# A change to a kernel

A Trainium2 kernel in raw Bass. Each change is traced through the code before it is run; then its result is given, and at the end why.

## The inputs

From the reference program:

~~~python
D_MODEL = 1024
BATCH = 1
SEQ = 512
DEPTH = 1
DEC_BATCH = 8
DEC_SEQ = 8
PAST_LEN = 4096
PAGE_SIZE = 128
H_M = 4
DH_M = D_MODEL // (2 * H_M)
W_M = H_M * DH_M
H_F = 8
DH_F = D_MODEL // (2 * H_F)
W_F = H_F * DH_F
D_MIX = W_M + W_F
N_IN = 4 * W_M + 2 * H_M + 3 * W_F + H_F
D_FF = -(-8 * D_MODEL // (3 * 256)) * 256
CHUNK = 128
Q_BLOCK = 128
FOX_F_BIAS = 4.0
EPS = 1e-6
kernel_name = 'hymba_mlstm_fox_decode_step'
_drawn_inputs = setup_inputs
def setup_inputs(seed: int = 0) -> dict:
    key = jax.random.key(seed)
    ks = jax.random.split(key, 24)
    n_pages = PAST_LEN // PAGE_SIZE
    n_pool = (DEC_BATCH * n_pages * 5) // 4
    nrm = lambda kk, shape, s=1.0: s * jax.random.normal(kk, shape, jnp.float32)
    return {
        'x_prompt': nrm(ks[0], (BATCH, SEQ, D_MODEL)),
        'x_sample': nrm(ks[1], (DEC_BATCH, DEC_SEQ, D_MODEL)),
        'cache_fox_k': nrm(ks[2], (DEPTH, n_pool, PAGE_SIZE, H_F, DH_F)),
        'cache_fox_v': nrm(ks[3], (DEPTH, n_pool, PAGE_SIZE, H_F, DH_F)),
        'cache_fox_logf': jax.nn.log_sigmoid(nrm(ks[4], (DEPTH, n_pool, PAGE_SIZE, H_F)) + FOX_F_BIAS),
        'page_table': jax.random.permutation(ks[5], n_pool)[: DEC_BATCH * n_pages].reshape(DEC_BATCH, n_pages).astype(jnp.int32),
        'state_mlstm_C': nrm(ks[6], (DEPTH, DEC_BATCH, H_M, DH_M, DH_M), 0.5),
        'state_mlstm_n': nrm(ks[7], (DEPTH, DEC_BATCH, H_M, DH_M), 0.5),
        'state_mlstm_m': nrm(ks[8], (DEPTH, DEC_BATCH, H_M)),
        'norm_mix_g': 1.0 + nrm(ks[9], (DEPTH, D_MODEL), 0.01),
        'w_in': nrm(ks[10], (DEPTH, D_MODEL, N_IN), D_MODEL ** -0.5),
        'b_m_igate': nrm(ks[11], (DEPTH, H_M), 0.1),
        'b_m_fgate': jnp.linspace(3.0, 6.0, H_M)[None, :] + nrm(ks[12], (DEPTH, H_M), 0.1),
        'b_f_fgate': FOX_F_BIAS + nrm(ks[13], (DEPTH, H_F), 0.1),
        'mlstm_head_g': 1.0 + nrm(ks[14], (DEPTH, W_M), 0.01),
        'w_out': nrm(ks[15], (DEPTH, D_MIX, D_MODEL), D_MIX ** -0.5),
        'norm_ffn_g': 1.0 + nrm(ks[16], (DEPTH, D_MODEL), 0.01),
        'w_gate': nrm(ks[17], (DEPTH, D_MODEL, D_FF), D_MODEL ** -0.5),
        'w_up': nrm(ks[18], (DEPTH, D_MODEL, D_FF), D_MODEL ** -0.5),
        'w_down': nrm(ks[19], (DEPTH, D_FF, D_MODEL), D_FF ** -0.5),
        'norm_final_g': 1.0 + nrm(ks[20], (D_MODEL,), 0.01),
    }
def setup_inputs(seed=0):
    import zlib
    import numpy as np
    out = dict(_drawn_inputs(seed))
    spreads = {}
    factors = {'cache_fox_logf': 3.644,
     'norm_mix_g': 2.931,
     'mlstm_head_g': 8.0,
     'norm_ffn_g': 8.0,
     'norm_final_g': 5.872}
    for name, (base, spread) in spreads.items():
        noise = np.random.default_rng([zlib.crc32(name.encode()), seed]).standard_normal(out[name].shape)
        drawn = base * np.exp(spread * noise) if base else spread * noise
        out[name] = jnp.asarray(drawn.astype(out[name].dtype))
    for name, factor in factors.items():
        out[name] = (out[name] * factor).astype(out[name].dtype)
    return out
~~~

## The kernel

This version passes the check below. Parts that the changes do not touch are left out, as marked.

~~~python
from contextlib import ExitStack
import numpy as np
import concourse.bass as bass
from concourse import mybir
F32 = mybir.dt.float32
F32R = mybir.dt.float32r
I32 = mybir.dt.int32
ALU = mybir.AluOpType
ACT = mybir.ActivationFunctionType
AX = mybir.AxisListType
P = 128
D = 1024
KT = D // P
SEQ, DB, DS = 512, 8, 8
NS = DB * DS
T = SEQ + NS
TH = T // 2
ST = SEQ // P
HM, DM = 4, 128
HF, DF = 8, 64
NJ = HF // 2
DFF = 2816
FT = DFF // P
PAGES, PAGE = 32, 128
PC = 4
NCH = PAGES // PC
CH = NCH + 1
PAST = PAGES * PAGE
EPS = 1e-6
NEG = -1e30
ROWS_F, ROWS_FF = 32, 64
GR = ROWS_FF + HF
QM, KM, VM, OM, QF, KF, VF = 0, 4, 8, 12, 16, 20, 24
NT_IN = 28
WT = KT * P
WSLOT = 2 * WT
ROUNDS = (12, 10)
U0_OUT = NT_IN
U0_FF = NT_IN + KT
H_AT, X_AT, W_AT = 0, 2 * KT * T, 3 * KT * T
PT_AT = W_AT + 6 * WT
ROWS_AT = PT_AT + NT_IN * T
ACT_AT = W_AT + 6 * WSLOT
STAGE_AT = ACT_AT + 2 * ROUNDS[0] * T
ARENA = STAGE_AT + 2 * T + 448
HALF, OTHER_HALF = range(0, PC // 2), range(PC // 2, PC)
K_AHEAD = 2
OUT_EARLY = 7
def constants():
# ... lines 50 to 55 left out
    block = np.zeros((P, DB))
    block[:NS] = s6 // DS == np.arange(DB)[None, :]
    new_mask = np.full((P, DB, NS), NEG)
    for b in range(DB):
# ... lines 60 to 83 left out
WIDE_COLS = 3 * P + NS + DB + DB * NS + 2 * P + NS + 2 * HM - 1
ROW_COLS = HM * P + HF * P + NS + 2 * T
def build(nc, A):
    ctx = ExitStack()
    with ctx:
        def sb(name, shape, dt=F32):
            return ctx.enter_context(nc.sbuf_tensor(name, shape, dt))
        def sem(name):
            return ctx.enter_context(nc.semaphore(name))
        PS = ctx.enter_context(nc.psum_tensor("PS", [P, 8, 512], F32))
# ... lines 94 to 148 left out
        at = [0]
        def take(words):
            at[0] += words
            assert at[0] <= ARENA, at[0]
            return arena[:, at[0] - words:at[0]]
        def rounded(name, words):
            at[0] += words
            assert at[0] <= ARENA, at[0]
            return nc.alloc_sbuf_tensor_at(name, [P, words], F32R, offset=base + 4 * (at[0] - words))[:, :]
        at[0] = H_AT
        h_hi = rounded("h_hi", KT * T).rearrange("p (k t) -> p k t", k=KT)
        h_lo = rounded("h_lo", KT * T).rearrange("p (k t) -> p k t", k=KT)
        at[0] = H_AT
        y = take(KT * T).rearrange("p (k t) -> p k t", k=KT)
# ... lines 163 to 165 left out
        at[0] = W_AT
        w_raw_in = [take(WT) for _ in range(2)]
        w_hi_in = [rounded(f"w_hi_in{i}", WT) for i in range(2)]
        w_lo_in = [rounded(f"w_lo_in{i}", WT) for i in range(2)]
        assert at[0] == PT_AT
        PT = take(NT_IN * T).rearrange("p (n t) -> p n t", n=NT_IN)
# ... lines 172 to 226 left out
        at[0] = W_AT
        w_raw = [take(WSLOT) for _ in range(2)]
        w_hi = [rounded(f"w_hi{i}", WSLOT) for i in range(2)]
        w_lo = [rounded(f"w_lo{i}", WSLOT) for i in range(2)]
        assert at[0] == ACT_AT
        act_hi = rounded("act_hi", ROUNDS[0] * T).rearrange("p (n t) -> p n t", n=ROUNDS[0])
        act_lo = rounded("act_lo", ROUNDS[0] * T).rearrange("p (n t) -> p n t", n=ROUNDS[0])
        stage = take(2 * T).rearrange("p (a t) -> p a t", a=2)
        bscr = nc.dram_tensor("bias_scratch", [DB, HF, PAST], F32, kind="Internal").ap()
        names = """wide_in const_in x_in0 x_in1 x_in2 x_in3 x_again small_in state_in idx_in lg_in w_in0 w_in1
# ... lines 237 to 239 left out
            gate_evac gate_step gate_act rows_ready rows_act wg_used page_step page_sum page_done
            unit_done gate_done tile_evac silu_done act_ready act_hi_done act_done wh_ready wl_ready nh_ready nhi_ready mixed sig_ready qk_scaled new_copied
            nat_done nat_out_v nat_out_s cat_done cat_evac newb_ready
            mb_done mb_evac wm_ready nq_ready vw_ready gated mg_ready me_ready ms_done mst_ready mnd_done mint_done num_out hn_ready
# ... lines 244 to 248 left out
        S = {n: sem(n) for n in names}
# ... lines 250 to 256 left out
        def pair(b):
            return PS[:, b:b + 2, 0:TH]
        def halves(ap):
            return ap.rearrange("p (a t) -> p a t", a=2)
        def stepped(ap, offset, dims):
            return bass.AP(ap.tensor, ap.offset + offset, [ap.ap[0], *dims])
        def hold_here(eng):
            eng.sem_inc(S["passed"], 1)
        def pages(eng, ring, sems, cache, b, c, part=range(PC)):
            hold_here(eng)
            slot = c % 4
            for g in part:
                pg = eng.value_load(ptab[0:1, bass.ds(b * PAGES + c * PC + g, 1)], min_val=0,
                                    max_val=A["npool"] - 1)
                dst = ring[slot][:, g]
                if cache is A["K"]:
                    dst = dst.rearrange("p j k -> p (j k)")
                eng.dma_start(dst, cache[bass.ds(pg, 1), :, :].rearrange("a p n -> p (a n)"))\
                   .then_inc(sems[slot], 16)
        blk = ctx.enter_context(nc.Block())
        @blk.sync
        def _(sp):
# ... lines 279 to 287 left out
            sp.dma_start(nst[:, :, :], A["n"]).then_inc(S["small_in"], 16)
            def stream(slots, src, n, words, u0, then=lambda: None):
                def load(i, s):
                    v = i * 2 + (u0 + s - 1)
                    if not (isinstance(i, int) and v < 1):
                        sp.wait_ge(S["wl_ready"], v)
                    a = src[i * 2 + s] if isinstance(i, int) else \
                        src[bass.ds(i * 2 + s, 1), :, :].rearrange("a p n -> p (a n)")
                    sp.dma_start(slots[s][:, 0:words], a).then_inc(w_in[s], 16)
                for s in range(2):
                    load(0, s)
                then()
                with sp.Fori(1, n // 2) as i:
                    for s in range(2):
                        load(i, s)
            stream(w_raw_in, A["win"], NT_IN, WT, 0)
            sp.wait_ge(S["unit_done"], NT_IN)
            sp.dma_start(ctm[:, :, :, :], A["C"]).then_inc(S["state_in"], 16)
            def load_keys(b, c):
                if c >= 4:
                    sp.wait_ge(S["sc_done"], b * CH + c - 3)
                elif not (isinstance(b, int) and b == 0):
                    sp.wait_ge(S["sc_done"], (b - 1) * CH + c + 5)
                pages(sp, kring, k_in, A["K"], b, c, HALF if isinstance(b, int) and b == 0 else range(PC))
            def load_bias(b, par, wait):
                if wait:
                    sp.wait_ge(S["sc_evac"], (b - 1) * CH)
                for h in range(HF):
                    src = bass.AP(bscr.tensor, b * (HF * PAST) + h * PAST, [[0, DS], [1, PAST]])
                    sp.dma_start(bias[par][h * DS:(h + 1) * DS, :], src).then_inc(bias_in[par], 16)
# ... lines 318 to 322 left out
            sp.wait_ge(S["mmix"], HM)
            load_bias(0, 0, False)
            load_bias(1, 1, False)
            sp.wait_ge(S["fo_done"], HF * ST)
            sp.wait_ge(S["fo_evac"], HF)
# ... lines 328 to 331 left out
            def batch(b, next_par):
                for c in range(NCH):
                    load_keys(b, c)
                    if c == 3 and next_par is not None:
                        load_bias(b + 1, next_par, True)
            batch(1, 0)
# ... lines 338 to 340 left out
            batch(DB - 2, 1)
            batch(DB - 1, None)
            for c in range(NCH):
                sp.wait_ge(S["pv_done"], (DB - 1) * CH + c - 3 if c >= 4 else (DB - 2) * CH + c + 5)
# ... lines 345 to 347 left out
            def x_again():
                sp.wait_ge(S["mixed"], KT)
                sp.dma_start(xT[:, :, :], A["x"]).then_inc(S["x_again"], 16)
            stream(w_raw, A["wout"], KT, WT, U0_OUT, x_again)
            u0 = U0_FF
            for r, n in enumerate(ROUNDS):
                stream(w_raw, A[f"wgu{r}"], n, 2 * WT, u0)
                stream(w_raw, A[f"wdown{r}"], KT, n * P, u0 + n)
                u0 += n + KT
            for kt in range(KT):
# ... lines 358 to 361 left out
        def _(pool):
# ... lines 363 to 366 left out
            pool.wait_ge(S["idx_in"], 16)
            def split_low(i, s, raw, hi, lo, words, u0):
                u = i * 2 + (u0 + s)
                pool.wait_ge(S["wh_ready"], u + 1)
                nc.gpsimd.tensor_tensor(lo[s][:, 0:words], raw[s][:, 0:words], hi[s][:, 0:words].bitcast(F32),
                                        ALU.subtract).then_inc(S["wl_ready"], 1)
            def split_lows(n, raw, hi, lo, words, u0, first=0):
                with pool.Fori(first, n // 2) as i:
                    for s in range(2):
                        split_low(i, s, raw, hi, lo, words, u0)
            for s in range(2):
                split_low(0, s, w_raw_in, w_hi_in, w_lo_in, WT, 0)
            pool.wait_ge(S["nh_ready"], KT)
            for half in range(2):
                nc.gpsimd.indirect_dma_start(
                    lg[:, half, :, :].rearrange("p h k -> p (h k)"), None, A["logf"],
                    bass.IndirectOffsetOnAxis(ap=pidx[:, half:half + 1], axis=0)).then_inc(S["lg_in"], 16)
            split_lows(NT_IN, w_raw_in, w_hi_in, w_lo_in, WT, 0, first=1)
            pool.wait_ge(S["page_done"], 1)
            for b in range(DB):
# ... lines 387 to 399 left out
            for h in range(HM):
                if h:
                    pool.wait_ge(S["ct_done"], 2 * h)
                p.tensor_scalar(wm[0:NS, :], block_of[0:NS, :], cat[0:NS, ST, h:h + 1], None, ALU.mult)\
                    .then_inc(S["wm_ready"], 1)
                pool.wait_ge(S["wm_ready"], h + 1)
# ... lines 406 to 422 left out
            def first_keys(c):
                if c >= 4:
                    pool.wait_ge(S["sc_done"], c - 3)
                pages(pool, kring, k_first, A["K"], 0, c, OTHER_HALF)
# ... lines 427 to 432 left out
            def queries(b, par):
                if not (isinstance(b, int) and b < 2):
                    pool.wait_ge(S["sc_done"], (b - 1) * CH)
                for p2 in range(2):
                    rows = slice(p2 * DF, p2 * DF + DF)
                    dst = stepped(qbd[rows, par, :, :], p2 * DS, [[NS + 2 * DS, NJ], [1, DS]])
                    nc.gpsimd.tensor_copy(dst, qf_new[rows, :, bass.ds(b * DS, DS)]).then_inc(S["q_ready"], 1)
# ... lines 440 to 447 left out
            def batch(b, par):
                for c in range(NCH):
                    if c >= 4:
                        pool.wait_ge(S["pv_done"], b * CH + c - 3)
                    elif not (isinstance(b, int) and b == 0):
                        pool.wait_ge(S["pv_done"], (b - 1) * CH + c + 5)
                    pages(pool, vring, v_in, A["V"], b, c, HALF if isinstance(b, int) and b == DB - 1 else range(PC))
                    if c == 2 and par is not None:
                        queries(b + 2, par)
            batch(0, 0)
            batch(1, 1)
            with pool.Fori(1, DB // 2 - 1) as i:
                batch(2 * i, 0)
                batch(2 * i + 1, 1)
            batch(DB - 2, None)
            batch(DB - 1, None)
            split_lows(KT, w_raw, w_hi, w_lo, WT, U0_OUT)
            u0 = U0_FF
            for n in ROUNDS:
                split_lows(n, w_raw, w_hi, w_lo, 2 * WT, u0)
                split_lows(KT, w_raw, w_hi, w_lo, n * P, u0 + n)
                u0 += n + KT
        @blk.scalar
        def _(act):
            a = nc.scalar
            def root(n):
                act.wait_ge(S["sq_used"], KT * (n + 1))
                a.activation(halves(rb[:, :]), pair(4), ACT.Sqrt, bias=epsc[:, 0:1], scale=1.0 / D)\
                    .then_inc(S["root_done"], 1)
            act.wait_ge(S["zeroed"], 2)
            root(0)
            def split_high(u, s, raw, hi, words, first=False):
                act.wait_ge(w_in[s], (u - s) * 8 + 16)
                if not first:
                    act.wait_ge(S["unit_done"], u - 1)
                    act.wait_ge(S["wl_ready"], u - 1)
                a.copy(hi[s][:, 0:words], raw[s][:, 0:words]).then_inc(S["wh_ready"], 1)
            def normalised(n):
                for kt in range(KT):
                    act.wait_ge(S["nh_ready"], n * KT + kt + 1)
                    a.copy(h_hi[:, kt, :], sq[:, kt % 2, :]).then_inc(S["nhi_ready"], 1)
            split_high(0, 0, w_raw_in, w_hi_in, WT, True)
            split_high(1, 1, w_raw_in, w_hi_in, WT, True)
            normalised(0)
            act.wait_ge(S["gate_step"], 1)
            a.activation(ge, gu, ACT.Exp).then_inc(S["gate_act"], 1)
            act.wait_ge(S["gate_step"], 3)
            a.activation(gu, gu, ACT.Ln).then_inc(S["gate_act"], 1)
            def projected(i, ahead):
                for t in range(4):
                    u = i * 4 + t
                    if t < ahead:
                        split_high(u + 2, t % 2, w_raw_in, w_hi_in, WT)
                    act.wait_ge(S["unit_done"], u + 1)
                    dst = PT[:, bass.ds(u, 1), :].rearrange("p a (g t) -> p (a g) t", g=2)
                    a.copy(dst, pair(2 * t)).then_inc(S["tile_evac"], 1)
# ... lines 504 to 523 left out
            def head_rows(h):
                act.wait_ge(S["mb_done"], h + 1)
                if h >= 2:
                    act.wait_ge(S["hn_ready"], h - 1)
                a.activation(halves(nmb), pair(0), ACT.Copy, scale=-1.0).then_inc(S["mb_evac"], 1)
                a.copy(wib[:, h % 2, :], PS[:, 1, TH:TH + NS]).then_inc(S["mb_evac"], 1)
            def square_head(h):
                act.wait_ge(S["hn_ready"], h + 1)
                act.wait_ge(S["num_out"], h + 1)
                a.activation(hs[:, h, :], mixT[:, h, :], ACT.Square).then_inc(S["squared"], 1)
# ... lines 534 to 564 left out
            def fox_biases(h):
                act.wait_ge(S["fb_done"], h + 1)
                if h:
                    act.wait_ge(S["f_max"], ST * h)
                a.copy(ncb, PS[:, 0, :]).then_inc(S["fb_evac"], 1)
# ... lines 570 to 594 left out
            def sample(b):
                first = isinstance(b, int) and b == 0
                for c in range(CH + 1):
                    if c < CH:
                        n = NS if c == NCH else PC * PAGE
                        if c == 0:
                            act.wait_ge(S["mx_ready"], b + 1)
                            if not first:
                                act.wait_ge(S["sum_read"], b)
                        if not (first and c < 3):
                            act.wait_ge(S["pt_done"], b * CH + c - 2)
                        a.activation(probs[0:NS, c % 3, 0:n], scores[0:NS, c * 512:c * 512 + n], ACT.Exp,
                                     bias=snm[:, 1:2], accum_out=ssum[:, c:c + 1]).then_inc(S["p_ready"], 1)
                    if c >= 1:
                        d = c - 1
                        act.wait_ge(S["pt_done"], b * CH + d + 1)
                        if not (first and d < 3):
                            act.wait_ge(S["pv_done"], b * CH + d - 2)
                        rows, g = (P, PC) if d < NCH else (NS, 1)
                        a.copy(p_t[d % 3][0:rows, 0:g, 0:NS],
                               PS[0:rows, 3 + d % 3, 0:g * NS].rearrange("p (g c) -> p g c", g=g))\
                            .then_inc(S["ph_ready"], 1)
                    if c < NCH:
                        if isinstance(b, int) and b == DB - 1:
                            act.wait_ge(v_in[c % 4], 16 * PC * 2 * b + 8 * PC * (c // 4 + 1))
                            act.wait_ge(v_last[c % 4], 8 * PC * (c // 4 + 1))
                        else:
                            act.wait_ge(v_in[c % 4], 16 * PC * (2 * b + (c // 4 + 1)))
                        if c >= 2:
                            act.wait_ge(S["pv_done"], b * CH + c - 1)
                        elif not first:
                            act.wait_ge(S["pv_done"], b * CH + c - 2)
                        for g in (0, 2):
                            a.copy(v_hi[c % 2][:, g:g + 2, :], vring[c % 4][:, g:g + 2, :])\
                                .then_inc(S["vh_ready"], 1)
            sample(0)
            with act.Fori(1, DB - 1) as b:
                sample(b)
            sample(DB - 1)
            def mixed_highs(tiles):
                for kt in tiles:
                    a.copy(h_hi[:, kt, :], mixT[:, kt, :]).then_inc(S["nhi_ready"], 1)
            def split_highs(n, words, u0, first=0):
                with act.Fori(first, n // 2) as i:
                    for s in range(2):
                        split_high(i * 2 + (u0 + s), s, w_raw, w_hi, words)
            act.wait_ge(S["sc_done"], DB * CH)
            mixed_highs(range(HM))
            act.wait_ge(S["pt_done"], DB * CH)
            for s in range(2):
                split_high(U0_OUT + s, s, w_raw, w_hi, WT)
            act.wait_ge(S["pv_done"], DB * CH)
            act.wait_ge(S["ot_evac"], 2 * DB)
            mixed_highs(range(HM, KT))
            split_highs(KT, WT, U0_OUT, first=1)
            split_high(U0_FF, 0, w_raw, w_hi, 2 * WT)
            split_high(U0_FF + 1, 1, w_raw, w_hi, 2 * WT)
            root(1)
            normalised(1)
            u0, f0 = U0_FF, 0
            for r, n in enumerate(ROUNDS):
                def hidden(i, ahead, u0=u0, f0=f0):
                    for t in range(2):
                        m = i * 2 + t
                        if ahead:
                            split_high(m + (u0 + 2), t, w_raw, w_hi, 2 * WT)
                        act.wait_ge(S["gate_done"], m + (f0 + 1))
                        if not (f0 == 0 and isinstance(i, int) and i == 0):
                            act.wait_ge(S["act_done"], m + (f0 - 1))
                        a.activation(halves(stage[:, t, :]), pair(4 * t), ACT.Silu).then_inc(S["silu_done"], 1)
                        act.wait_ge(S["act_ready"], m + (f0 + 1))
                        a.copy(act_hi[:, bass.ds(m, 1), :].rearrange("p a t -> p (a t)"), stage[:, t, :])\
                            .then_inc(S["act_hi_done"], 1)
                hidden(0, True)
                with act.Fori(1, n // 2 - 1) as i:
                    hidden(i, True)
                hidden(n // 2 - 1, False)
                split_highs(KT, n * P, u0 + n)
                u0 += n + KT
                f0 += n
                if r + 1 < len(ROUNDS):
                    split_high(u0, 0, w_raw, w_hi, 2 * WT)
                    split_high(u0 + 1, 1, w_raw, w_hi, 2 * WT)
            root(2)
        @blk.vector
        def _(dve):
            v = nc.vector
            def square(kt, u, t):
                if not (isinstance(u, int) and u < 2):
                    dve.wait_ge(S["sq_used"], u - 1)
                x_tile = xT[:, bass.ds(kt, 1), :].rearrange("p a t -> p (a t)")
                v.tensor_tensor(stage[:, t, :], x_tile, x_tile, ALU.mult).then_inc(S["sq_ready"], 1)
            def norm(n, highs):
                dve.wait_ge(S["root_done"], n + 1)
                v.reciprocal(rb, rb).then_inc(S["rinv_done"], 1)
                dve.wait_ge(S["rinv_done"], n + 1)
                def scaled(kt, out, done):
                    v.scalar_tensor_tensor(out=out, in0=xT[:, kt, :],
                                           scalar=gains[:, n * KT + kt:n * KT + kt + 1],
                                           in1=rb, op0=ALU.mult, op1=ALU.mult).then_inc(S[done], 1)
                def low_half(kt):
                    dve.wait_ge(S["nhi_ready"], highs + kt + 1)
                    v.tensor_tensor(h_lo[:, kt, :], sq[:, kt % 2, :], h_hi[:, kt, :].bitcast(F32), ALU.subtract)\
                        .then_inc(S["h_ready"], 1)
                if n == 2:
                    for kt in range(KT):
                        scaled(kt, y[:, kt, :], "y_ready")
                    return
                for kt in range(KT):
                    if kt >= 2:
                        low_half(kt - 2)
                        dve.wait_ge(S["h_ready"], n * KT + kt - 1)
                        if n == 0:
                            dve.wait_ge(S["wg_used"], kt - 1)
                    scaled(kt, sq[:, kt % 2, :], "nh_ready")
                low_half(KT - 2)
                low_half(KT - 1)
            for kt in range(KT):
                if kt % 2 == 0:
                    dve.wait_ge(x_in[kt // 2], 16)
                square(kt, kt, kt % 2)
            dve.wait_ge(S["wide_in"], 16)
            dve.wait_ge(S["const_in"], 2 * 16)
            norm(0, 0)
            st = [0]
            def step(ins):
                st[0] += 1
                ins.then_inc(S["gate_step"], 1)
                dve.wait_ge(S["gate_step"], st[0])
            dve.wait_ge(S["small_in"], 5 * 16)
            dve.wait_ge(S["wg_used"], KT)
            v.tensor_scalar(halves(gx), PS[0:GR, 6:8, 0:TH], gbias[:, 0:1], None, ALU.add)\
                .then_inc(S["gate_evac"], 1)
            dve.wait_ge(S["gate_evac"], 1)
            step(v.scalar_tensor_tensor(out=gu, in0=gx, scalar=-1.0, in1=gx, op0=ALU.mult, op1=ALU.min))
            dve.wait_ge(S["gate_act"], 1)
            step(v.tensor_scalar(gu, ge, 1.0, None, ALU.add))
            step(v.tensor_scalar(gd, gu, 1.0, None, ALU.subtract))
            dve.wait_ge(S["gate_act"], 2)
            step(v.tensor_tensor(gu, gu, ge, ALU.mult))
# ... lines 735 to 738 left out
            step(v.tensor_tensor(gu, gu, ge, ALU.add))
            step(v.tensor_scalar(gd, gx, 0.0, None, ALU.min))
            step(v.tensor_tensor(gd, gd, gu, ALU.subtract))
            v.tensor_copy(li, gx[0:HM, :])
# ... lines 743 to 756 left out
            v.tensor_tensor(dec[:, :], mst[:, :], m_last[:, :, DS - 1], ALU.subtract)
            v.tensor_scalar(nml[:, :], m_top[:, SEQ - 1:SEQ], -1.0, None, ALU.mult)
            a0_new = a0[:, SEQ:T].rearrange("p (b q) -> p b q", b=DB)
            v.tensor_tensor(a0_new, a0_new, m_last[:, :, DS - 1:DS].broadcast_to([HM, DB, DS]), ALU.subtract)
            v.tensor_copy(mout[:, 0:1], mt[:, SEQ - 1:SEQ])
            v.tensor_copy(mout[:, 1:1 + DB], mt[:, SEQ:T].rearrange("p (b q) -> p b q", b=DB)[:, :, DS - 1])
            step(v.tensor_tensor_scan(ncf[:, :], keep[:, :], lff[:, :], 0.0, ALU.mult, ALU.add))
            v.tensor_scalar(ncf[:, :], ncf[:, :], -1.0, None, ALU.mult).then_inc(S["rows_ready"], 1)
            dve.wait_ge(S["lg_in"], 32)
            for half in range(2):
# ... lines 767 to 771 left out
            dve.wait_ge(S["tile_evac"], KM + HM)
            v.tensor_scalar(PT[:, KM:KM + HM, :], PT[:, KM:KM + HM, :], DM ** -0.5, None, ALU.mult)\
                .then_inc(S["qk_scaled"], 1)
            dve.wait_ge(S["tile_evac"], QF + NJ)
            v.tensor_scalar(PT[:, QF:QF + NJ, :], PT[:, QF:QF + NJ, :], DF ** -0.5, None, ALU.mult)\
                .then_inc(S["qk_scaled"], 1)
            dve.wait_ge(S["qk_scaled"], 2)
# ... lines 779 to 795 left out
            R = ROWS_F + HM
# ... lines 797 to 808 left out
            def mstep(ins):
                mdv[0] += 1
                ins.then_inc(S["mdv"], 1)
                dve.wait_ge(S["mdv"], mdv[0])
            def weigh(h, i):
                n = h * (ST + 1) + i
                rows, w = (P, SEQ - i * P) if i < ST else (NS, NS)
                dve.wait_ge(S["me_ready"], n + 1)
                dve.wait_ge(S["ms_done"], n + 1)
                if n >= 2:
                    dve.wait_ge(S["mnd_done"], n - 1)
                v.tensor_tensor(mstt[0:rows, n % 2, 0:w], PS[0:rows, 4 + n % 2, 0:w], me[0:rows, n % 2, 0:w],
                                ALU.mult).then_inc(S["mst_ready"], 1)
            def states(h):
                v.tensor_tensor(ctm[:, h], ctm[:, h], decb[:, h, :].unsqueeze(2).broadcast_to([P, DB, P]), ALU.mult)
                mstep(v.tensor_tensor(nnew[:, h, :], nst[:, h, :], decb[:, h, :], ALU.mult))
                dve.wait_ge(S["ct_done"], 2 * h + 2)
                c2 = ctm[:, h].rearrange("p (a b) v -> p a (b v)", a=2)
                v.tensor_tensor(c2, PS[:, 2:4, :], c2, ALU.add)
                dve.wait_ge(S["ctp_out"], h + 1)
                v.tensor_tensor(nnew[:, h, :], ctp[:, h, DM + 1:], nnew[:, h, :], ALU.add)\
                    .then_inc(S["ct_out"], 1)
# ... lines 831 to 877 left out
            def fstep(ins):
                fd[0] += 1
                ins.then_inc(S["f_dve"], 1)
                dve.wait_ge(S["f_dve"], fd[0])
            for h in range(HF):
# ... lines 883 to 885 left out
                for i in range(ST):
# ... lines 887 to 892 left out
                    if i:
                        fstep(v.tensor_tensor_reduce(scp[:, i, 0:lo], PS[:, 1 + i, 0:lo], ncb[:, 0:lo], 1.0,
                                                     NEG, ALU.add, ALU.max, fmx[:, 1, i:i + 1]))
                        fstep(v.tensor_tensor(fmx[:, 0, i:i + 1], fmx[:, 0, i:i + 1], fmx[:, 1, i:i + 1], ALU.max))
                    v.tensor_scalar(fmx[:, 2, i:i + 1], fmx[:, 0, i:i + 1], -1.0, None, ALU.mult)\
                        .then_inc(S["f_max"], 1)
                for i in range(ST):
                    dve.wait_ge(S["f_exp"], h * ST + i + 1)
                    fstep(v.reciprocal(fmx[:, 4, i:i + 1], fmx[:, 3, i:i + 1]))
                    v.tensor_scalar(pp[:, i, 0:(i + 1) * P], pp[:, i, 0:(i + 1) * P], fmx[:, 4, i:i + 1], None,
                                    ALU.mult).then_inc(S["f_pn"], 1)
            dve.wait_ge(S["new_copied"], 3)
# ... lines 905 to 910 left out
            def score(b, par, c):
# ... lines 912 to 915 left out
                dve.wait_ge(S["sc_done"], b * CH + c + 1)
                if not (isinstance(b, int) and b == 0):
                    dve.wait_ge(S["p_ready"], (b - 1) * CH + c + 1)
                if c < NCH:
# ... lines 920 to 926 left out
            def low_values(b, c):
                for g in (0, 2):
                    dve.wait_ge(S["vh_ready"], b * (2 * NCH) + (2 * c + g // 2 + 2))
                    v.tensor_tensor(v_lo[c % 4][:, g:g + 2, :], vring[c % 4][:, g:g + 2, :],
                                    v_hi[c % 2][:, g:g + 2, :].bitcast(F32), ALU.subtract)\
                        .then_inc(S["vl_ready"], 1)
            def low_probs(b, c):
                rows, g = (P, PC) if c < NCH else (NS, 1)
                dve.wait_ge(S["ph_ready"], b * CH + c + 1)
                v.tensor_tensor(p_t[c % 3][0:rows, 0:g, NS:2 * NS],
                                PS[0:rows, 3 + c % 3, 0:g * NS].rearrange("p (g c) -> p g c", g=g),
                                p_t[c % 3][0:rows, 0:g, 0:NS].bitcast(F32), ALU.subtract)\
                    .then_inc(S["pl_ready"], 1)
            def sample(b, par, qk, pv, ot):
                for c in range(CH):
                    if qk:
                        score(b, par, c)
                    if pv and c >= 1:
                        low_probs(b - 1, c - 1)
                    if pv and c < NCH:
                        low_values(b - 1, c)
                    if ot and c == 2:
                        dve.wait_ge(S["ot_done"], b - 1)
                        for p2 in range(2):
                            rows = slice(p2 * DF, p2 * DF + DF)
                            src = stepped(PS[rows, 7, 0:NJ * NS], p2 * DS, [[NS + 2 * DS, NJ], [1, DS]])
                            v.tensor_copy(mixT[rows, NJ:2 * NJ, bass.ds((b - 2) * DS + SEQ, DS)], src)\
                                .then_inc(S["ot_evac"], 1)
                if qk:
                    dve.wait_ge(S["sc_evac"], (b + 1) * CH)
                    v.tensor_reduce(smx[:, NCH:CH], scores[0:NS, PAST:PAST + NS], AX.X, ALU.max)\
                        .then_inc(S["max_step"], 1)
                    dve.wait_ge(S["max_step"], b * 2 + 1)
                    v.tensor_reduce(snm[:, 0:1], smx[:, :], AX.X, ALU.max).then_inc(S["max_step"], 1)
                    dve.wait_ge(S["max_step"], b * 2 + 2)
                    v.tensor_scalar(snm[:, 1:2], snm[:, 0:1], -1.0, None, ALU.mult).then_inc(S["mx_ready"], 1)
                if pv:
                    low_probs(b - 1, NCH)
                    dve.wait_ge(S["p_ready"], b * CH)
                    v.tensor_reduce(sri[0:NS, 0:1], ssum[:, :], AX.X, ALU.add).then_inc(S["sum_read"], 1)
                    dve.wait_ge(S["sum_read"], b * 1)
                    v.reciprocal(sri[0:NS, 1:2], sri[0:NS, 0:1])
                    v.reciprocal(sri[NS:2 * NS, 1:2], sri[0:NS, 0:1]).then_inc(S["sum_ready"], 1)
                    dve.wait_ge(S["sum_ready"], b * 1)
                    dve.wait_ge(S["pv_done"], b * CH)
                    if ot:
                        dve.wait_ge(S["ot_done"], b - 1)
                    v.tensor_scalar(osb[:, :], PS[:, 6, :], sri[:, 1:2], None, ALU.mult)\
                        .then_inc(S["o_ready"], 1)
            sample(0, 0, True, False, False)
            sample(1, 1, True, True, False)
            with dve.Fori(1, DB // 2) as i:
                sample(2 * i, 0, True, True, True)
                sample(2 * i + 1, 1, True, True, True)
            sample(DB, 0, False, True, True)
            def mixed_lows(tiles):
                for kt in tiles:
                    dve.wait_ge(S["nhi_ready"], KT + kt + 1)
                    v.tensor_tensor(h_lo[:, kt, :], mixT[:, kt, :], h_hi[:, kt, :].bitcast(F32), ALU.subtract)\
                        .then_inc(S["mixed"], 1)
            mixed_lows(range(HM))
            sample(DB + 1, 0, False, False, True)
            dve.wait_ge(S["ot_evac"], 2 * DB)
            mixed_lows(range(HM, KT))
            def residual(u0, evacuated, squares=None):
                with dve.Fori(0, KT // 2) as i:
                    for t in range(2):
                        dve.wait_ge(S["unit_done"], i * 2 + (u0 + t + 1))
                        dst = xT[:, bass.ds(i * 2 + t, 1), :].rearrange("p a (g t) -> p (a g) t", g=2)
                        v.tensor_tensor(dst, pair(2 * t), dst, ALU.add).then_inc(S["tile_evac"], 1)
                        if squares is not None:
                            dve.wait_ge(S["tile_evac"], i * 2 + (evacuated + t + 1))
                            square(i * 2 + t, i * 2 + (squares * KT + t), t)
            dve.wait_ge(S["x_again"], 16)
            residual(U0_OUT, U0_OUT, squares=1)
            dve.wait_ge(S["tile_evac"], U0_FF)
            norm(1, 2 * KT)
            u0, f0 = U0_FF, 0
            for r, n in enumerate(ROUNDS):
                with dve.Fori(0, n // 2) as i:
                    for t in range(2):
                        m = i * 2 + t
                        dve.wait_ge(S["unit_done"], m + (u0 + 1))
                        dve.wait_ge(S["silu_done"], m + (f0 + 1))
                        v.tensor_tensor(halves(stage[:, t, :]), pair(4 * t + 2), halves(stage[:, t, :]), ALU.mult)\
                            .then_inc(S["act_ready"], 1)
                        dve.wait_ge(S["act_hi_done"], m + (f0 + 1))
                        v.tensor_tensor(act_lo[:, bass.ds(m, 1), :].rearrange("p a t -> p (a t)"), stage[:, t, :],
                                        act_hi[:, bass.ds(m, 1), :].rearrange("p a t -> p (a t)").bitcast(F32),
                                        ALU.subtract).then_inc(S["act_done"], 1)
                residual(u0 + n, U0_FF + r * KT, squares=2 if n == ROUNDS[-1] else None)
                u0 += n + KT
                f0 += n
            dve.wait_ge(S["tile_evac"], U0_FF + 2 * KT)
            norm(2, 3 * KT)
        @blk.tensor
        def _(pe):
            mm = nc.tensor.matmul
            def ssq(n, kt, t):
                pe.wait_ge(S["sq_ready"], kt + (n * KT + 1))
                for g in range(2):
                    last = mm(PS[:, 4 + g, 0:TH], ones, stage[:, t, g * TH:(g + 1) * TH],
                              start=(isinstance(kt, int) and kt == 0), stop=(isinstance(kt, int) and kt == KT - 1))
                last.then_inc(S["sq_used"], 1)
            def product_step(bk, hi, lo, x_hi, x_lo, kt, kts):
                for n, (w, x) in enumerate(((hi, x_hi), (hi, x_lo), (lo, x_hi))):
                    for g in range(2):
                        last = mm(PS[:, bk + g, 0:TH], w(kt), x[:, kt, g * TH:(g + 1) * TH],
                                  start=(kt == 0 and n == 0), stop=(kt == kts - 1 and n == 2))
                return last
            def product(bk, hi, lo, x_hi, x_lo, kts):
                for kt in range(kts):
                    last = product_step(bk, hi, lo, x_hi, x_lo, kt, kts)
                return last
            def weight_tile(ring, s, n, kts):
                w = ring[s][:, n * kts * P:(n + 1) * kts * P].rearrange("p (k c) -> p k c", k=kts)
                return lambda kt: w[:, kt, :]
            pe.wait_ge(S["wide_in"], 16)
# ... lines 1045 to 1048 left out
            for kt in range(KT + 2):
# ... lines 1050 to 1055 left out
                if kt >= 2:
# ... lines 1057 to 1059 left out
                    for t in range(2):
                        last = product_step(2 * t, weight_tile(w_hi_in, t, 0, KT), weight_tile(w_lo_in, t, 0, KT),
                                            h_hi, h_lo, kt - 2, KT)
                        if kt - 2 == KT - 1:
                            last.then_inc(S["unit_done"], 1)
            def projected(i, first=False):
                for t in range(2 if first else 0, 4):
                    u = i * 4 + t
                    pe.wait_ge(S["wl_ready"], u + 1)
                    if not first:
                        pe.wait_ge(S["tile_evac"], u - 3)
                    elif t == 3:
                        pe.wait_ge(S["gate_evac"], 1)
                    product(2 * t, weight_tile(w_hi_in, t % 2, 0, KT), weight_tile(w_lo_in, t % 2, 0, KT),
                            h_hi, h_lo, KT).then_inc(S["unit_done"], 1)
            projected(0, True)
            with pe.Fori(1, NT_IN // 4) as i:
# ... lines 1077 to 1091 left out
            R = ROWS_F + HM
# ... lines 1093 to 1106 left out
            def head_rows(h):
                hc = slice(h * P, (h + 1) * P)
                for g in range(2):
                    mm(PS[:, g, 0:TH], sel4[:, hc], m_top[:, g * TH:(g + 1) * TH], start=True, stop=True)
                mm(PS[:, 1, TH:TH + NS], sel4[:, hc], winter[:, :], start=True, stop=True)\
                    .then_inc(S["mb_done"], 1)
            def logits(h, i):
                n = h * (ST + 1) + i
                if n >= 2:
                    pe.wait_ge(S["mst_ready"], n - 1)
                if h and i == 0:
                    pe.wait_ge(S["ctp_out"], h)
                rows = P if i < ST else NS
                end = SEQ if i < ST else T
                mm(PS[0:rows, 4 + n % 2, 0:end - i * P], PT[:, KM + h, i * P:i * P + rows],
                   PT[:, QM + h, i * P:end], start=True, stop=True).then_inc(S["ms_done"], 1)
# ... lines 1123 to 1186 left out
            def fox_scores(h):
                rows = slice((h % 2) * DF, (h % 2) * DF + DF)
                if h:
                    pe.wait_ge(S["fb_evac"], h)
                mm(PS[:, 0, :], sel8[:, h * P:(h + 1) * P], ncf[:, 0:SEQ], start=True, stop=True)\
                    .then_inc(S["fb_done"], 1)
                for i in range(ST):
                    if h:
                        pe.wait_ge(S["f_max"], (h - 1) * ST + i + 1)
                    mm(PS[:, 1 + i, 0:(i + 1) * P], PT[rows, QF + h // 2, i * P:(i + 1) * P],
                       PT[rows, KF + h // 2, 0:(i + 1) * P], start=True, stop=True).then_inc(S["fs_done"], 1)
            def fox_outputs(h):
                def turn(j):
                    n = h * ST + j
                    if n >= 2:
                        pe.wait_ge(S["ft_evac"], n - 1)
                    for t in range(j, ST):
                        last = nc.tensor.transpose(PS[:, 5 + j % 2, t * P:(t + 1) * P], pp[:, t, j * P:(j + 1) * P],
                                                   ident)
                    last.then_inc(S["ft_done"], 1)
                def weigh_values(j):
                    pe.wait_ge(S["ft_evac"], h * ST + j + 1)
                    mm(PS[0:DF, 7, j * P:SEQ], fnat[:, j, h * DF:(h + 1) * DF], pts[:, j % 2, j * P:SEQ],
                       start=(j == 0), stop=(j == ST - 1)).then_inc(S["fo_done"], 1)
# ... lines 1211 to 1228 left out
            def keys_by_queries(b, par, c):
                if c == 0:
                    pe.wait_ge(S["q_ready"], 2 * b + 2)
                if c < NCH:
                    if isinstance(b, int) and b == 0:
                        pe.wait_ge(k_first[c % 4], 8 * PC * (c // 4 + 1))
                        pe.wait_ge(k_in[c % 4], 8 * PC * (c // 4 + 1))
                    else:
                        pe.wait_ge(k_in[c % 4], 16 * PC * (2 * b + c // 4))
                if not (isinstance(b, int) and b == 0 and c < 3):
                    pe.wait_ge(S["sc_evac"], b * CH + c - 2)
                w = PC * PAGE if c < NCH else NS
# ... lines 1241 to 1244 left out
            def turn_probs(b, c):
                pe.wait_ge(S["p_ready"], b * CH + c + 1)
                if not (isinstance(b, int) and b == 0 and c < 3):
                    pe.wait_ge(S["pl_ready"], b * CH + c - 2)
                hold_here(pe)
                for g in range(PC if c < NCH else 1):
                    w = P if c < NCH else NS
                    last = nc.tensor.transpose(PS[0:w, 3 + c % 3, g * NS:(g + 1) * NS],
                                               probs[0:NS, c % 3, g * P:g * P + w], ident[0:NS, 0:NS])
                last.then_inc(S["pt_done"], 1)
            def values(b, c):
                pe.wait_ge(S["pl_ready"], b * CH + c + 1)
                if c == 0 and not (isinstance(b, int) and b == 0):
                    pe.wait_ge(S["o_ready"], b)
                if c < NCH:
                    for g in range(PC):
                        if g % 2 == 0:
                            pe.wait_ge(S["vl_ready"], b * (2 * NCH) + (2 * c + g // 2 + 1))
                        mm(PS[:, 6, :], p_t[c % 3][:, g, :], v_hi[c % 2][:, g, :], start=(c == 0 and g == 0), stop=False)
                        last = mm(PS[:, 6, :], p_t[c % 3][:, g, :], v_lo[c % 4][:, g, :], start=False, stop=False)
                else:
                    mm(PS[:, 6, :], p_t[c % 3][0:NS, 0, :], vn_hi[0:NS, :], start=False, stop=False)
                    last = mm(PS[:, 6, :], p_t[c % 3][0:NS, 0, :], vn_lo[0:NS, :], start=False, stop=True)
                last.then_inc(S["pv_done"], 1)
            def turn_out(b):
                pe.wait_ge(S["o_ready"], b + 1)
                if not (isinstance(b, int) and b == 0):
                    pe.wait_ge(S["ot_evac"], 2 * b)
                for j in range(NJ):
                    last = mm(PS[:, 7, j * NS:(j + 1) * NS], osb[:, j * P:(j + 1) * P], fold, start=True, stop=True)
                last.then_inc(S["ot_done"], 1)
            def sample(b, par, qk, pv, ot):
                for c in range(CH + 2):
                    if qk and c < CH:
                        keys_by_queries(b, par, c)
                    if ot and c == 1:
                        turn_out(b - 2)
                    if pv and 1 <= c <= CH:
                        turn_probs(b - 1, c - 1)
                    if pv and c >= 2:
                        values(b - 1, c - 2)
            sample(0, 0, True, False, False)
            pe.wait_ge(S["vn_ready"], 1)
            pe.wait_ge(S["fo_evac"], HF)
            sample(1, 1, True, True, False)
            with pe.Fori(1, DB // 2) as i:
                sample(2 * i, 0, True, True, True)
                sample(2 * i + 1, 1, True, True, True)
            sample(DB, 0, False, True, True)
            turn_out(DB - 1)
            pe.wait_ge(S["ot_evac"], 2 * DB)
            def model_tiles(u0, evacuated, x_hi, x_lo, kts, squares=None):
                def two(i):
                    for s in range(2):
                        pe.wait_ge(S["wl_ready"], i * 2 + (u0 + s + 1))
                        pe.wait_ge(S["tile_evac"], i * 2 + (evacuated + s - 1))
                        for kt in range(kts):
                            if u0 == U0_OUT and isinstance(i, int) and s == 0:
                                pe.wait_ge(S["mixed"], kt + 1)
                            last = product_step(2 * s, weight_tile(w_hi, s, 0, kts), weight_tile(w_lo, s, 0, kts),
                                                x_hi, x_lo, kt, kts)
                        last.then_inc(S["unit_done"], 1)
                        if squares is not None and not (isinstance(i, int) and s == 0):
                            ssq(squares, i * 2 + (s - 1), 1 - s)
                two(0)
                with pe.Fori(1, KT // 2) as i:
                    two(i)
                if squares is not None:
                    ssq(squares, KT - 1, 1)
            model_tiles(U0_OUT, U0_OUT, h_hi, h_lo, KT, squares=1)
            u0, f0, down0 = U0_FF, 0, U0_FF
            for n in ROUNDS:
                def hidden(i, u0=u0, f0=f0):
                    for s in range(2):
                        first = f0 == 0 and isinstance(i, int)
                        pe.wait_ge(S["wl_ready"], i * 2 + (u0 + s + 1))
                        if not first:
                            pe.wait_ge(S["act_ready"], i * 2 + (f0 + s - 1))
                        for kt in range(KT):
                            if first and s == 0:
                                pe.wait_ge(S["h_ready"], KT + kt + 1)
                            for t in range(2):
                                last = product_step(4 * s + 2 * t, weight_tile(w_hi, s, t, KT),
                                                    weight_tile(w_lo, s, t, KT), h_hi, h_lo, kt, KT)
                                if kt == KT - 1:
                                    last.then_inc(S[("gate_done", "unit_done")[t]], 1)
                pe.wait_ge(S["tile_evac"], down0)
                hidden(0)
                with pe.Fori(1, n // 2) as i:
                    hidden(i)
                f0 += n
                pe.wait_ge(S["act_done"], f0)
                model_tiles(u0 + n, down0, act_hi, act_lo, n, squares=2 if n == ROUNDS[-1] else None)
                u0 += n + KT
                down0 += KT
def kernel(**inputs):
    import concourse.bacc as bacc
    from concourse.bass_utils import run_bass_kernel_spmd
    f = {k: np.asarray(v) for k, v in inputs.items()}
    def tiles(w):
        return w.reshape(w.shape[0] // P, P, w.shape[1]).transpose(1, 0, 2)
    def units(w, width):
        k, n = w.shape
        return w.reshape(k // P, P, n // width, width).transpose(2, 1, 0, 3).reshape(n // width, P, -1)
    w_in = f["w_in"][0]
    g0, f0 = 4 * HM * DM, 4 * HM * DM + 2 * HM
    wgate = np.zeros((D, GR), np.float32)
    wgate[:, 0:HM] = w_in[:, g0:g0 + HM]
    wgate[:, ROWS_F:ROWS_F + HM] = w_in[:, g0 + HM:g0 + 2 * HM]
    wgate[:, ROWS_FF:ROWS_FF + HF] = w_in[:, f0 + 3 * HF * DF:]
    gbias = np.zeros((GR, 1), np.float32)
    gbias[0:HM, 0] = f["b_m_igate"][0]
    gbias[ROWS_F:ROWS_F + HM, 0] = f["b_m_fgate"][0]
    gbias[ROWS_FF:, 0] = f["b_f_fgate"][0]
    cols = np.concatenate([w_in[:, :g0], w_in[:, f0:f0 + 3 * HF * DF]], axis=1)
    wide, rows = constants()
    gate_up = np.concatenate([units(f["w_gate"][0], P), units(f["w_up"][0], P)], axis=2)
    x = np.concatenate([f["x_prompt"].reshape(SEQ, D), f["x_sample"].reshape(NS, D)], axis=0)
    pool_k, pool_v, pool_f = f["cache_fox_k"][0], f["cache_fox_v"][0], f["cache_fox_logf"][0]
    npool = pool_k.shape[0]
    table = f["page_table"].reshape(-1)
    arrays = {
        "x": x.T.reshape(KT, P, T).transpose(1, 0, 2),
        "wide": wide,
        "rows": rows,
        "gains": np.concatenate([f["norm_mix_g"].reshape(KT, P), f["norm_ffn_g"].reshape(KT, P),
                                 f["norm_final_g"].reshape(KT, P), f["mlstm_head_g"].reshape(HM, P)]).T,
        "wgate": tiles(wgate),
        "gbias": gbias,
        "win": units(cols, P),
        "wout": units(f["w_out"][0], P),
        "ptab": table.reshape(1, -1),
        "pidx": table.reshape(2, P).T,
        "m": f["state_mlstm_m"][0].T,
        "n": f["state_mlstm_n"][0].transpose(2, 1, 0),
        "C": f["state_mlstm_C"][0].transpose(3, 1, 0, 2),
        "K": pool_k.reshape(npool, PAGE, NJ, 2 * DF).transpose(0, 3, 2, 1).reshape(npool, P, NJ * PAGE),
        "V": pool_v.reshape(npool, PAGE, HF * DF),
        "logf": pool_f.transpose(0, 2, 1).reshape(npool, HF * PAGE),
    }
    first = 0
    for r, n in enumerate(ROUNDS):
        arrays[f"wgu{r}"] = gate_up[first:first + n]
        arrays[f"wdown{r}"] = units(f["w_down"][0][first * P:(first + n) * P], P)
        first += n
    outs = {
        "o_y": (P, KT, T), "o_kf": (P, NJ, T), "o_vf": (P, NJ, T), "o_logf": (HF, T), "o_m": (HM, 1 + DB),
        "o_C": (P, HM, DB, DM), "o_n": (P, HM, DB), "o_Cp": (P, HM, DM + 1),
    }
    nc = bacc.Bacc("TRN2", target_bir_lowering=False, num_devices=1)
    arrays = {k: np.ascontiguousarray(a) for k, a in arrays.items()}
    A = {k: nc.dram_tensor("in_" + k, a.shape, mybir.dt.from_np(a.dtype), kind="ExternalInput").ap()
         for k, a in arrays.items()}
    for k, s in outs.items():
        A[k] = nc.dram_tensor(k, s, F32, kind="ExternalOutput").ap()
# ... lines 1400 to 1402 left out
    def tokens(a):
        a = a.transpose(2, 1, 0).reshape(T, -1)
        return a[:SEQ], a[SEQ:].reshape(DB, DS, -1)
# ... lines 1406 to 1417 left out
~~~

## The check

Each version is built for the chip and then run in the instruction-level simulator with its race detector on. The run must end, and the outputs must be finite and agree with the reference within bounds. A version can fail by a data race, a semaphore race, a deadlock, NaN or inf, wrong values, a read of memory that it has not written, or a refusal by the build. The simulator fills memory that was never written with NaN and refuses most reads of bytes that still belong to an earlier tile.

## Change 1, to the kernel above

~~~diff
--- before.py
+++ after.py
@@ -653,11 +653,10 @@
             normalised(1)
             u0, f0 = U0_FF, 0
             for r, n in enumerate(ROUNDS):
-                def hidden(i, ahead, u0=u0, f0=f0):
+                def hidden(i, words, u0=u0, f0=f0):
                     for t in range(2):
                         m = i * 2 + t
-                        if ahead:
-                            split_high(m + (u0 + 2), t, w_raw, w_hi, 2 * WT)
+                        split_high(m + (u0 + 2), t, w_raw, w_hi, words)
                         act.wait_ge(S["gate_done"], m + (f0 + 1))
                         if not (f0 == 0 and isinstance(i, int) and i == 0):
                             act.wait_ge(S["act_done"], m + (f0 - 1))
@@ -665,11 +664,11 @@
                         act.wait_ge(S["act_ready"], m + (f0 + 1))
                         a.copy(act_hi[:, bass.ds(m, 1), :].rearrange("p a t -> p (a t)"), stage[:, t, :])\
                             .then_inc(S["act_hi_done"], 1)
-                hidden(0, True)
+                hidden(0, 2 * WT)
                 with act.Fori(1, n // 2 - 1) as i:
-                    hidden(i, True)
-                hidden(n // 2 - 1, False)
-                split_highs(KT, n * P, u0 + n)
+                    hidden(i, 2 * WT)
+                hidden(n // 2 - 1, n * P)
+                split_highs(KT, n * P, u0 + n, first=1)
                 u0 += n + KT
                 f0 += n
                 if r + 1 < len(ROUNDS):
@@ -1293,14 +1292,14 @@
             sample(DB, 0, False, True, True)
             turn_out(DB - 1)
             pe.wait_ge(S["ot_evac"], 2 * DB)
-            def model_tiles(u0, evacuated, x_hi, x_lo, kts, squares=None):
+            def model_tiles(u0, evacuated, x_hi, x_lo, kts, x_ready, x_before, squares=None):
                 def two(i):
                     for s in range(2):
                         pe.wait_ge(S["wl_ready"], i * 2 + (u0 + s + 1))
                         pe.wait_ge(S["tile_evac"], i * 2 + (evacuated + s - 1))
                         for kt in range(kts):
-                            if u0 == U0_OUT and isinstance(i, int) and s == 0:
-                                pe.wait_ge(S["mixed"], kt + 1)
+                            if isinstance(i, int) and s == 0:
+                                pe.wait_ge(S[x_ready], x_before + kt + 1)
                             last = product_step(2 * s, weight_tile(w_hi, s, 0, kts), weight_tile(w_lo, s, 0, kts),
                                                 x_hi, x_lo, kt, kts)
                         last.then_inc(S["unit_done"], 1)
@@ -1311,7 +1310,7 @@
                     two(i)
                 if squares is not None:
                     ssq(squares, KT - 1, 1)
-            model_tiles(U0_OUT, U0_OUT, h_hi, h_lo, KT, squares=1)
+            model_tiles(U0_OUT, U0_OUT, h_hi, h_lo, KT, "mixed", 0, squares=1)
             u0, f0, down0 = U0_FF, 0, U0_FF
             for n in ROUNDS:
                 def hidden(i, u0=u0, f0=f0):
@@ -1332,9 +1331,8 @@
                 hidden(0)
                 with pe.Fori(1, n // 2) as i:
                     hidden(i)
+                model_tiles(u0 + n, down0, act_hi, act_lo, n, "act_done", f0, squares=2 if n == ROUNDS[-1] else None)
                 f0 += n
-                pe.wait_ge(S["act_done"], f0)
-                model_tiles(u0 + n, down0, act_hi, act_lo, n, squares=2 if n == ROUNDS[-1] else None)
                 u0 += n + KT
                 down0 += KT
 def kernel(**inputs):
~~~

### Trace

1. The diff, hunk by hunk.
 - ACT `hidden`: the flag `ahead` becomes `words`, so `split_high(m + (u0 + 2), ...)` is always issued. It touches `w_raw`, `w_hi`, `w_in`, `wh_ready`.
 - ACT callers: the last pair now splits down units 0 and 1 with `n * P` words, and `split_highs` starts at `first=1`.
 - PE `model_tiles`: new parameters `x_ready` and `x_before`. The per-kt wait now applies to every call, in the first trip at s=0. Its products touch banks 0 to 3.
 - PE wout call: passes `"mixed", 0`.
 - PE round loop: `pe.wait_ge(S["act_done"], f0)` after `f0 += n` is removed. The down call now uses `"act_done", f0` with the old f0.

2. Unit numbers. U0_FF = 28 + 8 = 36. In round 0, n = 12 and f0 = 0. Hidden units are 36..47 and down units 48..55. In round 1, u0 = 56 and n = 10, with hidden units 56..65 and down units 66..73. All starts are even, so slot s matches the parity of the unit.

3. Does every unit still get exactly one high split, in order? Before round 0, units 36 and 37 are split. `hidden(0)` splits 38 and 39, the loop i=1..4 splits 40..47, and `hidden(5, 1536)` splits 48 and 49. `split_highs(KT, 1536, 48, first=1)` covers i=1..3, units 50..55. Then 56 and 57 follow, as before. Round 1: `hidden(4, 1280)` splits 66 and 67, and the rest is 68..73. Each unit appears once, and `wh_ready` rises in unit order.

4. Are the early splits of 48 and 49 safe on their slots? For u=48, s=0: `w_in[0]` must reach 48*8+16 = 400, which is 25 loads of slot 0, units 0,2,...,48. The load of 48 waits for `wl_ready` 47, meaning low split 46 has finished with raw slot 0. `unit_done` 47 means PE finished unit 46, the last reader of `w_hi[0]`. `wl_ready` 47 means Pool's read of it is over. For u=49: `unit_done` 48 means unit 47 is complete. The copied width n*P = 1536 equals the loaded width and fits WSLOT = 2048. These accesses are ordered by the waits in `split_high`.

5. Could the earlier split deadlock ACT against PE? At t=1 of the last pair ACT waits for `unit_done` 48 before Silu of m=11. PE's unit 47 needs `wl_ready` 48 (high split of 47, issued in trip i=4) and `act_ready` 0+10+1-1 = 10, which is m=9. Neither depends on Silu(11). Pool's low split of 48 needs only `wh_ready` 49. Afterwards PE's first down tile waits for `act_done` up to 12, and ACT has by then passed the split of 49 and can issue Silu(11). No cycle is formed.

6. Does the per-kt wait cover the moving operand? At kt, PE reads `act_hi[:, kt]` and `act_lo[:, kt]`. DVE increments `act_done` after writing `act_lo[m]`, itself after `act_hi_done`. Waiting for f0 + kt + 1 covers both tiles for m = kt. In round 1 f0 = 12, and `act_done` 13 is m=0 of that round. The later tiles (s=1, i≥1) come after the kt = n-1 wait. The operand side is covered, and `act_done` has one producer with rising values.

7. The removed wait also stood in front of PSUM reuse, so what now protects the banks? The hidden stage uses banks 4*s + 2*t: even m uses 0,1 for gate and 2,3 for up; odd m uses 4..7. For round 0, m=10 leaves its gate in banks 0,1, read by `a.activation(halves(stage[:, t, :]), pair(4 * t), ACT.Silu)` with t=0. m=11 uses 4..7.

8. The first down matmul is `product_step(2 * s, ...)` with s=0, bank 0, `start=True`. PE waits before it, in order:
 - `wl_ready` >= 48+0+1 = 49;
 - `tile_evac` >= 36-1 = 35, long passed;
 - `act_done` >= 0+0+1 = 1, long passed.
 The last wait in the hidden stage was `act_ready` 10 (m=9).
 None of the last three names Silu of m=10.

9. Can `wl_ready` 49 imply it indirectly? That is Pool's low split of unit 48, which waits for `wh_ready` 49. ACT produces that with `split_high(m + (u0 + 2), ...)` at m=10, u=48. In `hidden`, this copy precedes `act.wait_ge(S["gate_done"], ...)` and Silu(10). So the chain ends at an ACT instruction issued before the Silu. Before the change, `split_high(48)` came after all of `hidden(5, False)`, and `act_done` 12 was waited for as well; both orderings are now gone.

10. Another path through PE's kt waits? `act_done` 11 would imply Silu(10), since DVE waits for `silu_done` 11 before m=10's product. PE reaches that wait only at kt=10. The matmuls of kt=0..9 to banks 0,1 come before it. So the write of bank 0 at kt=0 and ACT's read of banks 0,1 for m=10 have no order either way. PE may finish unit 47 late enough that Silu has usually ended, but that is timing and not a semaphore. The Trainium skill's PSUM page says a TensorE write and a ScalarE read of one bank and quadrant at once raise a collision, and asks for a semaphore guard by bank.

11. The same in round 1: Silu of m=8 (count 21) reads banks 0,1. The first down matmul waits for `wl_ready` 67, `tile_evac` 43 and `act_done` 13. High split 66 precedes Silu(m=8) on ACT. It is open again.

12. Remaining banks. Tile s=1 writes banks 2,3, last read by DVE's product for m=10. It follows the kt=11 wait for `act_done` 12, so it is ordered. `ssq` in round 1 writes banks 4,5 after `act_done` 22, past the reads of m=9's banks. The wout call keeps its `mixed` waits 1..8 unchanged.

13. Forecast. The split order, slots and absence of a cycle hold, and the operands are guarded tile by tile. What fails is the unguarded reuse of PSUM banks 0,1: PE's first down-projection matmul against ACT's Silu of the next-to-last hidden tile. It is first met in round 0. A race detector following semaphores should report it whatever the timing; wrong values would need Silu to run late.

Verdict before the run: it fails with a data race (chance of passing: 6 in 100).

### Result

The version failed with a data race.

~~~text
PsumBankConflict: PSUM bank conflict (core 0): PE WRITE(PS) and the earlier Activation READ(PS) both use PSUM bank 0, partitions 0-31, and nothing orders them: the earlier instruction is Activation instruction #547 and engine PE is only synchronized with Activation instructions through #546.
Prior Instruction I-8059 : ACT Activation wait:S[act_done]>=9 out=[dt.float32@arena_set+39936:[[41536, 128], [1, 576]]] in=[dt.float32@PS_set:[[4096, 128], [512, 2], [1, 288]], 0, 1, 0] func=ActivationFunctionType.Silu  update:S[silu_done]++1
Current Instruction I-12656 :  PE Matmult wait:S[act_done]>=1 out=[dt.float32@PS_set:[[4096, 128], [1, 288]]] in=[dt.float32r@act_hi_70_set:[[6912, 128], [1, 288]], dt.float32r@w_hi0_66_set:[[2048, 128], [1, 128]]] start_tensor_calc=True stop_tensor_calc=False tile_size=(128, 128) tile_position=(0, 0) 
~~~

## Trying a fix

Steps 8 to 10 found this: I-8059, waiting `act_done` 9, is Silu of m=10; I-12656, waiting `act_done` 1, is round 0's first down matmul on bank 0. Both rounds need PE to wait for `silu_done` f0+n-1, keeping the operand waits tile by tile.

~~~diff
--- before.py
+++ after.py
@@ -1332,4 +1332,5 @@
                 with pe.Fori(1, n // 2) as i:
                     hidden(i)
+                pe.wait_ge(S["silu_done"], f0 + n - 1)
                 model_tiles(u0 + n, down0, act_hi, act_lo, n, "act_done", f0, squares=2 if n == ROUNDS[-1] else None)
                 f0 += n
~~~

The counts are 11 and 21, Silu of m=10 and m=8, the last readers of banks 0,1. Of PE's work, those Silus need only hidden units issued earlier, so no cycle forms. ACT alone raises `silu_done`, in order, so the uncounted increment is safe. Banks 2,3 stay behind the last `act_done` wait. The remaining risk is a second fault that the stop hid, which the splits and slots do not suggest. Chance of passing: 93 in 100.

The patched version passed the check.

The run confirms that `silu_done` 11 and 21 order PE behind the Silus without a reported cycle; the patched version was not run on a chip. It cures the fault. The early splits and per-tile operand waits stay; given up is the overlap of the first down matmuls with that Silu. Another place, untried, is ACT's `hidden`: with `split_high` below the Silu, `wl_ready` would carry the order.

## Why change 1 failed

Two engines on one PSUM bank and quadrant need a semaphore between them: the message demands that order, and the Trainium skill's PSUM page says that a collision is not arbitrated. The removed `pe.wait_ge(S["act_done"], f0)`, with f0 already raised, had ordered every Silu of the round. The per-tile waits guard the operands tile by tile, but the first of them that implies the Silu comes only after PE has already written banks 0,1. A chip is harmed if the accesses overlap; whether timing keeps them apart was not run.

The trace in hindsight. The forecast was right, and steps 8 to 10 decided it. The result settles the doubt in step 9 about an indirect order. Step 11's second race, Silu of m=8 in round 1, was not reached by the failing run; the patched version closes it with `silu_done` 21.

To carry over. When one whole-stage wait is split into per-tile waits on an operand, check which PSUM banks the old wait also freed. If producer work is moved ahead of the last reader of such a bank on its engine, check that the remaining semaphore chain still passes through that reader.
